# A change to a kernel

A Trainium2 kernel in Tile. Each change is traced through the code before it is run; then its result is given, and at the end why.

## The inputs

From the reference program:

~~~python
D_MODEL = 1024
BATCH = 1
SEQ = 256
DEPTH = 1
HEAD_DIM = 64
N_HEADS_A = 8
N_KV_A = 2
GQA_GROUP = N_HEADS_A // N_KV_A
N_HEADS_B = 8
WIDTH_A = N_HEADS_A * HEAD_DIM
WIDTH_B = N_HEADS_B * HEAD_DIM
KV_WIDTH_A = N_KV_A * HEAD_DIM
IN_WIDTH = WIDTH_A + 2 * KV_WIDTH_A + 3 * WIDTH_B
D_FF = 2816
CONV_WIDTH = 3
GRID_W = 64
ROPE_THETA = 10000.0
ROPE_AXIS_DIM = HEAD_DIM // 2
Q_BLOCK = 128
DIL_BLOCK = 64
DILATED_PATTERNS = ((128, 1), (512, 4), (2048, 16))
NORM_EPS = 1e-6
NEG_INF = -1e30
DEPTH_2 = 2
CTX_LEN = 256
ATT_HEADS = 8
ATT_HEAD_DIM = 64
ATT_QK_DIM = ATT_HEADS * 2 * ATT_HEAD_DIM
ATT_V_DIM = ATT_HEADS * 2 * ATT_HEAD_DIM
ROPE_BASE = 10000.0
ROPE_PAIRS = ATT_HEAD_DIM // 4
SSD_D_INNER = 2 * D_MODEL
SSD_HEAD_DIM = 64
SSD_HEADS = SSD_D_INNER // SSD_HEAD_DIM
SSD_GROUPS = 8
SSD_STATE = 128
SSD_CONV = 5
SSD_CHUNK = 128
SSD_CONV_DIM = SSD_D_INNER + 2 * SSD_GROUPS * SSD_STATE
D_FF_2 = 4 * D_MODEL
N_BRANCH = 2
N_MOD = 6
_drawn_inputs = setup_inputs
def setup_inputs(seed=0):
    out = dict(first_inputs(seed))
    for name, value in second_inputs(seed + 1).items():
        if name != "x":
            out[name + "_2"] = value
    return out
def setup_inputs(seed=0):
    import zlib
    import numpy as np
    out = dict(_drawn_inputs(seed))
    spreads = {}
    factors = {'conv_b': 4.52,
     'norm_mix_g_2': 4.553,
     'conv_b_2': 8.0,
     'ssd_d_2': 8.0,
     'ssd_norm_g_2': 7.683,
     'lambda_q1_2': 4.79,
     'lambda_k1_2': 8.0,
     'lambda_q2_2': 8.0,
     'lambda_k2_2': 8.0,
     'attn_subln_g_2': 8.0}
    for name, (base, spread) in spreads.items():
        noise = np.random.default_rng([zlib.crc32(name.encode()), seed]).standard_normal(out[name].shape)
        drawn = base * np.exp(spread * noise) if base else spread * noise
        out[name] = __import__('jax').numpy.asarray(drawn.astype(out[name].dtype))
    for name, factor in factors.items():
        out[name] = (out[name] * factor).astype(out[name].dtype)
    return out
~~~

## The kernel

This version passes the check below. Parts that the changes do not touch are left out, as marked.

~~~python
import math
from contextlib import ExitStack
from itertools import islice
import numpy as np
import concourse.bacc as bacc
import concourse.bass as bass
import concourse.tile as tile
from concourse import mybir
from concourse.bass_utils import run_bass_kernel_spmd
F32 = mybir.dt.float32
F32R = mybir.dt.float32r
I32 = mybir.dt.int32
# ... lines 13 to 18 left out
P = 128
# ... lines 20 to 51 left out
ROPE1 = np.arange(64).reshape(2, 2, 16).transpose(1, 0, 2).reshape(-1)
SOON = 250
CUTS = [slice(a, b) for a, b in ((0, 2), (2, 4), (4, 6), (6, 8))]
NWARM = 12
NEED_ROWS = 3
B1_STEP = [7] * 12 + [2.8] * 6
# ... lines 58 to 65 stand in the diff
    ([("ga", 0), ("ga", 1), ("ga", 2), ("ga", 3), ("gs", 0)],
     [[("ao", 0)], [("ao", 1)], [("ao", 2)], [("ao", 3)], [("gs", 1)], [], [("gs", 2)], [("gs", 3)]]),
)
class Stream:
    def __init__(self, gen, carry=False):
        self.gen, self.credit, self.carry = gen, 0, carry
    def run(self, columns):
        self.credit = columns + (self.credit if self.carry else 0)
        while self.credit > 0:
            n = next(self.gen, None)
            if n is None:
                break
            self.credit -= n
class Build:
# ... lines 80 to 82 left out
    def pool(self, name, bufs=1, space=None, reuse=None, side=None):
        kw = {} if side is None else {"side": side}
        if space is not None:
# ... lines 86 to 91 left out
        raw = self.wraw.tile([P, 8, 256], F32, tag="raw", name="raw")
# ... lines 93 to 112 left out
        raw = self.wraw.tile([P, 8, 256], F32, tag="raw", name="raw")
        nc.sync.dma_start(raw, src)
        hi = pool.tile([P, 8, 256], F32R, tag="whB", name="whB", bufs=bufs)
# ... lines 116 to 129 left out
    def mm2_g(self, outs, w, x, tok, k0=0, start=True, stop=True):
        kw = dict(skip_group_check=True)
        for k in range(8):
            xh, xl = x[0](k0 + k, tok), x[1](k0 + k, tok)
            for m in range(2):
                whi, wlo = w[m]
                self.mmul(outs[m], whi[:, k, :], xh, stop=False,
                          start=start and k == 0 and (m == 0 or outs[0].tensor is not outs[1].tensor), **kw)
# ... lines 138 to 140 left out
    def mm2(self, *args, **kw):
        for _ in self.mm2_g(*args, **kw):
            pass
    def mmA(self, *args, **kw):
        for _ in self.mmA_g(*args, **kw):
            pass
    def mmH_g(self, out, w, m, x, segs, **kw):
        for t in segs:
            yield from self.mmA_g(out[:, t], w, m, x, t, **kw)
    def mmH(self, *args, **kw):
        for _ in self.mmH_g(*args, **kw):
# ... lines 152 to 162 left out
    def mmB(self, *args, **kw):
        for _ in self.mmB_g(*args, **kw):
# ... lines 165 to 169 left out
    def soon(self):
        return self.tc.high_priority(offset=SOON)
# ... lines 172 to 180 left out
        for _ in range(3):
# ... lines 182 to 199 left out
        ps = self.psA.tile([P, 512], F32, tag="A", name="psw")
        for _ in range(n):
            self.mmul(ps[:, :P], self.one1, self.one1, start=True, stop=True)
    def rstd(self, accs, n, dim, pool, between=None, root=True):
# ... lines 204 to 230 left out
        pr = self.psC.tile([P, 512], F32, tag="C", name="psr")
# ... lines 232 to 251 left out
        self.wraw = es.enter_context(self.pool("wraw", 3))
        self.hp = es.enter_context(self.pool("hp"))
        self.dr = es.enter_context(self.pool("dr", space=DRAM))
        self.mm = es.enter_context(self.pool("mm", 3, space=PSUM))
        self.psA = es.enter_context(self.pool("psA", 2, space=PSUM))
        self.psB = es.enter_context(self.pool("psB", 1, space=PSUM))
        self.psC = es.enter_context(self.pool("psC", 1, space=PSUM))
        self.psD = es.enter_context(self.pool("psD", 1, space=PSUM))
# ... lines 260 to 292 left out
        for _ in self.ada_g(l, j, pool, (self.psD, "D")):
# ... lines 294 to 297 left out
        raw = pool.tile([P, 8, 256], F32, tag="araw", name="araw", bufs=2)
        self.nc.sync.dma_start(raw, self.a["ada"][l, i])
        return raw
    def ada_g(self, l, j, pool, psum, pend=None, raws=()):
        nc = self.nc
        raws = list(raws)
        ps = psum[0].tile([P, 512], F32, tag=psum[1], name="psada")
        for i in range(2):
            raw = raws.pop(0) if raws else self.ada_load1(l, 2 * j + i, pool)
            for kk in range(2):
                for q in range(4):
                    self.mmul(ps[32 * q:32 * q + 32, i * 256:(i + 1) * 256], self.cs[:, 2 * q + kk, :],
                                     raw[:, 2 * q + kk, :], start=kk == 0, stop=kk == 1,
                                     skip_group_check=True)
                yield 1024
        sb = pool.tile([P, 512], F32, tag="adasb", name="adasb")
        nc.scalar.copy(sb, ps)
        def later():
            pt = psum[0].tile([P, 512], F32, tag=psum[1], name="psadat")
            for i in range(4):
                self.transpose(pt[:, i * 128:(i + 1) * 128], sb[:, i * 128:(i + 1) * 128])
            m = self.mod[l][:, 4 * j:4 * j + 4, :]
            nc.vector.tensor_reduce(
                out=m, in_=pt.rearrange("p (t q r) -> p t r q", t=4, q=4)[:, :, 0:2, :], axis=AX.X, op=ADD)
            nc.vector.tensor_tensor(out=m, in0=m, in1=blast(self.vec(f"adab{l}", 4 * j, 4), 2), op=ADD)
        if pend is None:
            later()
        else:
            pend.append(later)
    def modcoef(self, l, which, g, col):
        nc = self.nc
        t = self.cp.tile([P, 8], F32, tag=f"A{which}{col}", name="Acoef")
# ... lines 330 to 332 left out
    def block1(self, xl, xc):
        nc, a = self.nc, self.a
        S = 256
        tk = slice(0, S)
        self.pin = True
        with ExitStack() as es:
            wk = es.enter_context(self.pool("b1", reuse="tile", side="right"))
            wf = es.enter_context(self.pool("wf", side="right"))
            ea = es.enter_context(ExitStack())
            wa = ea.enter_context(self.pool("b1a", reuse="tile"))
# ... lines 343 to 345 left out
            raw = self.wraw.tile([P, 8, 256], F32, tag="raw", name="raw")
            wkv = [wf.tile([P, 8, 256], F32R, tag=n, name=n, bufs=2) for n in ("whB", "wlB")]
# ... lines 348 to 350 left out
            acc = wa.tile([P, S], F32, name="sqa")
            pw = self.psC.tile([P, 512], F32, tag="C", name="psw")
            for _ in range(NWARM):
                self.mmul(pw[:, :P], self.one1, self.one1, start=True, stop=True)
            pskv = self.mm.tile([P, 512], F32, tag="mm", name="pskv")
            with self.tc.manual_schedule(engines={ENG.DVE, ENG.Activation}):
                for ks in CUTS:
# ... lines 358 to 363 left out
                    for t in range(2):
                        for _ in self.mmB_g(pskv[:, t * 256:(t + 1) * 256], wkv, hx, slice(t * 128, (t + 1) * 128),
                                            range(ks.start, ks.stop), t == 0):
                            pass
                for k in range(8):
                    if k == 0:
                        nc.scalar.activation(out=acc, in_=xl[:, k, :], func=AF.Square)
                    else:
                        sq = wa.tile([P, S], F32, tag="sq", name="sq", bufs=4)
# ... lines 373 to 376 left out
            rp = wa.tile([P, 256], F32, name="rp")
# ... lines 378 to 380 left out
            for nm, g in (("q", "qag"), ("k", "kag")):
                gc = wa.tile([P, 2, 64], F32, name="gc" + nm)
                gs = wa.tile([P, 2, 64], F32, name="gs" + nm)
# ... lines 384 to 391 left out
            qT = {nm: wa.tile([P, n, S], F32, name="T" + nm) for nm, n in (("qa", 4), ("qb", 4))}
            kT = {"ka": [wa.tile([P, 2, S], F32, name=f"Tka{i}") for i in range(2)], "kb": [xc[:, 4 * i:4 * i + 4, :] for i in range(2)]}
# ... lines 394 to 397 left out
            vA = wa.tile([P, 2, 128], F32, name="vA")
            vB = wa.tile([P, 2, 512], F32, name="vB")
            sq8 = wa.tile([P, 2, 8], F32, name="sq8")
            pend = []
            def flush():
                while pend:
                    pend.pop(0)()
# ... lines 405 to 409 left out
            def hstat(ps, n):
                sq = wa.tile([P, 2, 4, 64], F32, tag="hsq", name="hsq", bufs=2)[:, :, :n]
                nc.scalar.activation(out=sq, in_=ps, func=AF.Square)
                ms = wa.tile([P, 2, n], F32, tag=f"hms{n}", name="hms", bufs=2)
                nc.vector.tensor_reduce(out=ms, in_=sq, axis=AX.X, op=ADD)
                nc.vector.scalar_tensor_tensor(out=ms, in0=ms, scalar=1.0 / 64, in1=blast(rve, n), op0=MUL, op1=ADD)
                return self.rsqrt(ms.rearrange("p t h -> p (t h)"), wa, 2 * n, tag=f"hn{n}").rearrange("p (t h) -> p t h", t=2)
            def rope(ps, n, tab):
                gc, gs = tab
                y = wa.tile([P, 2, 4, 64], F32, tag="hy", name="hy", bufs=2)[:, :, :n]
                nc.vector.tensor_tensor(out=y, in0=ps, in1=b4(gc, n), op=MUL)
                y2 = wa.tile([P, 2, 4, 64], F32, tag="hy2", name="hy2")[:, :, :n]
                for x in range(2):
                    nc.vector.tensor_tensor(out=y2[:, :, :, 32 * x:32 * x + 32], in0=ps[:, :, :, 32 - 32 * x:64 - 32 * x],
                                            in1=b4(gs[:, :, 32 * x:32 * x + 32], n), op=MUL)
                nc.vector.tensor_tensor(out=y, in0=y, in1=y2, op=ADD)
                return y
            def products(ci):
                w = self.wloadB(a["w_in"][ci], wf, 2) if ci != 7 else w1
# ... lines 429 to 435 stand in the diff
            def turn4(y, dsts, scale=None):
                pt = self.mm.tile([P, 512], F32, tag="mm", name="ptq")
                for i in range(2):
                    for t in range(2):
                        self.transpose(pt[:, i * 256 + t * 128:i * 256 + t * 128 + 128], y[:, t, i * 128:(i + 1) * 128])
                p3 = pt.rearrange("p (i t) -> p i t", i=2)
                for rows, dst in dsts:
                    if scale is None:
# ... lines 444 to 447 left out
            def qk_g(ci, nm, q):
                ps = yield from products(ci)
                ps = ps.rearrange("p (t h d) -> p t h d", t=2, h=4)
                with self.soon():
                    y = qk_norm(ps, nm, q)
                def later():
                    js = slice(2 * q, 2 * q + 2)
                    dsts = [(slice(0, P), qT[nm][:, js, :])] if nm in qT else [(hrow[i], kT[nm][i][:, js, :]) for i in range(2)]
                    with self.soon():
                        turn4(y.rearrange("p t h d -> p t (h d)"), dsts, None if nm == "qa" else self.v1(nm + "c"))
                    ready.add((nm, q))
                pend.append(later)
            def qk_norm(ps, nm, q):
# ... lines 461 to 464 left out
                else:
                    if nm == "qb":
                        nc.vector.tensor_scalar(out=rs, in0=rs, scalar1=0.125, scalar2=None, op0=MUL)
                    y = wa.tile([P, 2, 4, 64], F32, tag="hy", name="hy", bufs=2)
                    nc.vector.tensor_tensor(out=y, in0=ps, in1=h64(rs), op=MUL)
                return y
            def v_g(ci, q):
                ps = yield from products(ci)
# ... lines 473 to 475 left out
                ready.add(("vb", q))
            def kv():
                p3 = pskv.rearrange("p (t c) -> p t c", t=2)
                for t in range(2):
                    nc.scalar.activation(out=vA[:, t, :], in_=p3[:, t, 128:], func=AF.Identity, scale=rt[:, t:t + 1])
                ps = p3[:, :, :128].rearrange("p t (h d) -> p t h d", h=2)
                rs = hstat(ps, 2)
                y = rope(ps, 2, tabs["k"])
                yd = wa.tile([P, 2, 2, 2, 64], F32, tag="hy2", name="yd")
                for i in range(2):
                    nc.vector.tensor_tensor(out=yd[:, :, :, i, :], in0=y, in1=h64(rs), op=MUL)
                pend.append(lambda: turn4(yd.rearrange("p t b i d -> p t (b i d)"), [(hrow[i], kT["ka"][i]) for i in range(2)]))
            mix = {"a": [wk.tile([P, 4, S], F32R, name="m" + n) for n in ("hi", "lo")]}
            sm, o, ss = {}, {}, {}
            for grp in "ab":
                sm[grp] = wk.tile([P, 2, 8], F32, name="sm" + grp)
                o[grp] = wk.tile([P, 2, 8, 64], F32, tag="o", name="o" + grp, bufs=2)
                ss[grp] = wk.tile([P, 2, 2], F32, name="ss" + grp)
            po = {}
            def scores(grp, h):
                j, i = h // 2, h % 2
                q_, k_ = (qT["qa"][:, j, :], kT["ka"][i][:, h // 4, :]) if grp == "a" else (qT["qb"][:, j, :], kT["kb"][i][:, j, :])
                ps = self.psA.tile([P, 512], F32, tag="A", name="pss")
                s3 = ps.rearrange("p (t k) -> p t k", t=2)
                for t in range(2):
                    self.mmul(s3[:, t, :], q_[:, t * 128:(t + 1) * 128], k_, start=True, stop=True)
                pr = wa.tile([P, 2, 256], F32, tag="pr", name="pr", bufs=3)
                mx = wa.tile([P, 2], F32, tag="mx", name="mx", bufs=3)
                if grp == "a":
                    nc.vector.tensor_reduce(out=mx, in_=s3, axis=AX.X, op=MAX, negate=True)
                    nc.vector.tensor_tensor(out=mx, in0=mx, in1=sq8[:, :, h], op=MUL)
                    src, sc = s3, [sq8[:, t, h:h + 1] for t in range(2)]
                else:
                    bt = wa.tile([P, 2, 256], F32, tag="bt", name="bt", bufs=2)
                    nc.sync.dma_start(bt, a["alibi"][h])
                    nc.vector.tensor_tensor(out=pr, in0=s3, in1=bt, op=ADD)
                    nc.vector.tensor_reduce(out=mx, in_=pr, axis=AX.X, op=MAX, negate=True)
                    src, sc = pr, [1.0, 1.0]
                for t in range(2):
                    nc.scalar.activation(out=pr[:, t, :], in_=src[:, t, :], func=AF.Exp, scale=sc[t],
                                         bias=mx[:, t:t + 1], accum_out=sm[grp][:, t, h:h + 1])
                return pr
            def turn(pr):
                pt = self.psB.tile([P, 512], F32, tag="B", name="ptp")
                for kt in range(2):
                    for t in range(2):
                        self.transpose(pt[:, kt * 256 + t * 128:kt * 256 + t * 128 + 128], pr[:, t, kt * 128:(kt + 1) * 128])
                pT = wa.tile([P, 2, 256], F32, tag="pT", name="pT", bufs=2)
                nc.scalar.copy(pT, pt.rearrange("p (a b) -> p a b", a=2))
                return pT
            def weigh(grp, h, pT):
                q, hh = h // 4, h % 4
                if hh == 0:
                    po[grp, q] = (self.psC if q == 0 else self.psD).tile([P, 512], F32, tag="CD"[q], name="po")
                ps = po[grp, q]
                for t in range(2):
                    for kt in range(2):
                        v = vA[:, kt, q * 64:(q + 1) * 64] if grp == "a" else vB[:, kt, h * 64:(h + 1) * 64]
                        self.mmul(ps[:, t * 256 + hh * 64:t * 256 + hh * 64 + 64], pT[:, kt, t * 128:(t + 1) * 128], v,
                                  start=kt == 0, stop=kt == 1, skip_group_check=True)
                if hh == 3:
                    hs = slice(4 * q, 4 * q + 4)
                    s = sm[grp][:, :, hs]
                    nc.vector.reciprocal(out=s, in_=s)
                    nc.vector.tensor_tensor(out=o[grp][:, :, hs], in0=ps.rearrange("p (t h d) -> p t h d", t=2, h=4), in1=h64(s), op=MUL)
                    for t in range(2):
                        junk = wk.tile([P, 256], F32, tag="junk", name="junk")
                        nc.scalar.activation(out=junk, in_=o[grp][:, t, hs].rearrange("p h d -> p (h d)"), func=AF.Square,
                                             accum_out=ss[grp][:, t, q:q + 1])
                if h == 7:
                    v = wk.tile([P, 2], F32, name="mv" + grp)
                    nc.vector.tensor_tensor(out=v, in0=ss[grp][:, :, 0], in1=ss[grp][:, :, 1], op=ADD)
                    nc.vector.tensor_scalar(out=v, in0=v, scalar1=1.0 / 512, scalar2=EPS, op0=MUL, op1=ADD)
                    r = self.rsqrt(v, wk, 2, tag="mr" + grp)
                    og = wk.tile([P, 512], F32, tag="og", name="og")
                    nc.sync.dma_start(og, a["oab"]["ab".index(grp)])
                    for t in range(2):
                        v = o[grp][:, t].rearrange("p h d -> p (h d)")
                        nc.vector.scalar_tensor_tensor(out=v, in0=v, scalar=r[:, t:t + 1], in1=og, op0=MUL, op1=MUL)
            def mixed(grp, parts=range(2)):
                if grp == "b":
# ... lines 557 to 563 stand in the diff
                                           o[grp][:, t].rearrange("p h d -> p (h d)")[:, (2 * i + m) * 128:(2 * i + m + 1) * 128])
                    ins = self.split(mhi[:, 2 * i:2 * i + 2], mlo[:, 2 * i:2 * i + 2], pt.rearrange("p (m t) -> p m t", m=2))
                return ins
            wo, pso = {}, {}
            def wout_g(c, half):
                if half == 0:
                    w = self.wloadB(a["w_out"][c], wf, 2)
                    wo[c] = [[v[:, :, m * 128:(m + 1) * 128] for v in w] for m in range(2)]
                    pso[c] = self.mm.tile([P, 512], F32, tag="mm", name="psx")
                for m in range(2):
                    for k in range(4 * half, 4 * half + 4):
                        whi, wlo = wo[c][m]
                        out = pso[c][:, m * 256:(m + 1) * 256]
                        xh, xl_ = [v[:, k - 4 * half, :S] for v in mix["ab"[half]]]
                        self.mmul(out, whi[:, k, :], xh, start=k == 0 and m == 0, stop=False, skip_group_check=True)
                        self.mmul(out, whi[:, k, :], xl_, start=False, stop=False, skip_group_check=True)
                        self.mmul(out, wlo[:, k, :], xh, start=False, stop=k == 7, skip_group_check=True)
                        yield 768
            def stream():
                ad = (n for j in range(NADA) for n in self.ada_g(0, j, wk, (self.mm, "mm"), pend))
                yield from v_g(7, 0)
                yield from qk_g(0, "qa", 0)
                for job in ((qk_g, 1, "qa", 1), (qk_g, 3, "qb", 0), (qk_g, 5, "kb", 0), (qk_g, 4, "qb", 1), (qk_g, 6, "kb", 1), (v_g, 8, 1)):
                    yield from job[0](*job[1:])
                    yield from islice(ad, 2)
                yield from islice(ad, 2)
                flush()
                for c in range(2):
                    yield from wout_g(c, 0)
                yield from ad
                flush()
            bg = Stream(stream(), True)
            bg.run(13 * 768)
            pn = self.psC.tile([P, 512], F32, tag="C", name="pst")
            for t in range(2):
                self.mmul(pn[:, t:t + 1], acc[:, t * 128:(t + 1) * 128], self.one1[:, :1], start=True, stop=True,
                          skip_group_check=True)
            rv = wa.tile([P, 2], F32, name="rv")
            nc.vector.tensor_scalar(out=rv, in0=pn[:, :2], scalar1=1.0 / 1024, scalar2=EPS, op0=MUL, op1=ADD)
            rve = wa.tile([P, 2], F32, name="rve")
            nc.vector.tensor_scalar(out=rve, in0=rv, scalar1=EPS, scalar2=None, op0=MUL)
            with self.soon():
                rt = self.rsqrt(rv, wa, 2, tag="rt")
                kv()
            self.ada_start(wk)
            units = [(g, h) for g in "ab" for h in range(8)]
            need = {("a", 0): [("qa", 0)], ("a", 4): [("qa", 1)], ("b", 0): [("qb", 0), ("kb", 0)], ("b", 4): [("qb", 1), ("kb", 1)]}
            n, prs, pts = len(units), {}, {}
            for i in range(n + 2):
                step = B1_STEP[i] * 256
                if i < n:
                    while not all(v in ready for v in need.get(units[i], [])):
                        bg.run(256)
                    if units[i] in need:
                        bg.credit = 0
                        bg.run(NEED_ROWS * 768)
                        bg.credit = 0
                    with self.soon():
                        prs[i] = scores(*units[i])
                bg.run(step)
                if i > 1:
                    grp, h = units[i - 2]
                    while grp == "b" and ("vb", h // 4) not in ready:
                        bg.run(256)
                    with self.soon():
                        weigh(grp, h, pts.pop(i - 2))
                bg.run(step)
# ... lines 631 to 642 stand in the diff
            with self.soon():
                ins = mixed("b")
            with self.tc.issue_after(ins):
                w2 = self.wload(a["w_out"][2])
            mx = [lambda k, t, i=i: mix["ab"[k // 4]][i][:, k % 4, t] for i in range(2)]
            ew = self.es.enter_context(ExitStack())
            wq = ew.enter_context(self.pool("sq2", reuse="tile"))
            sq_ = wq.tile([P, 2, S], F32, name="sqs")
            for c in range(4):
                if c < 2:
                    for _ in wout_g(c, 1):
# ... lines 654 to 659 left out
                else:
                    ps = self.mm.tile([P, 512], F32, tag="mm", name="psx")
                    for m in range(2):
                        if c == 3 and m == 1:
                            ps1 = self.mm.tile([P, 512], F32, tag="mm", name="psx")
# ... lines 665 to 690 left out
            pu = [self.mm.tile([P, 512], F32, tag="mm", name="psu") for _ in range(2)]
# ... lines 692 to 701 left out
        with ExitStack() as es:
# ... lines 703 to 717 left out
            pend = []
            ghi = wk.tile([P, 22, S], F32R, name="ghi")
            glo = wk.tile([P, 22, S], F32R, name="glo")
            for m in range(22):
                ys = []
                if m > 1:
                    w = self.wload(a["w_up"][m], after=after if m == 3 else ())
                    ps = self.mm.tile([P, 512], F32, tag="mm", name="psu")
                    us = [ps[:, i * 256:(i + 1) * 256] for i in range(2)]
                    if m == 2:
                        self.mm2(us, w, hx, tk)
                    else:
                        for i in range(2):
                            self.mmA(us[i], w, i, hx, tk)
                else:
                    us = [wk.tile([P, S], F32, tag=f"cy{i}", name="cu", bufs=4) for i in range(2)]
                    with self.tc.issue_after(after[1]):
                        for i in range(2):
                            nc.vector.tensor_tensor(out=us[i], in0=pu[m][:, i * 256:(i + 1) * 256], in1=rs, op=MUL)
                for i, u in enumerate(us):
                    ci = 2 * m + i
                    y = wk.tile([P, S], F32, tag=f"cy{i}", name="cy", bufs=4)
                    nc.scalar.activation(out=y, in_=u, func=AF.Identity, scale=self.v1("cw", 44 + ci, 1),
                                         bias=self.v1("cb", ci, 1))
                    nc.vector.scalar_tensor_tensor(out=y[:, 1:], in0=u[:, :S - 1], scalar=self.v1("cw", ci, 1),
                                                   in1=y[:, 1:], op0=MUL, op1=ADD)
                    nc.vector.scalar_tensor_tensor(out=y[:, :S - 1], in0=u[:, 1:], scalar=self.v1("cw", 88 + ci, 1),
# ... lines 745 to 749 left out
                while pend:
                    pend.pop()()
                if m in ADA_UP:
                    for _ in self.ada_g(0, NADA + ADA_UP.index(m), wk, (self.psD, "D"), pend):
# ... lines 754 to 758 left out
            accs, A = [], self.modcoef(0, 1, self.vec("nmix0"), 0)
            xa = wk.tile([P, 8, 256], F32, tag="araw", name="xa", bufs=2)
            for c in range(4):
                ps = [self.mm.tile([P, 512], F32, tag="mm", name=f"psd{m}") for m in range(2)]
                for k0, nk in ((0, 8), (8, 8), (16, 6)):
                    w = self.wload(a["w_down"][c, :, k0:k0 + nk, :], nk=nk)
                    for m in range(2):
                        self.mmA(ps[m][:, :S], w, m, gx, tk, nk=nk, k0=k0, start=k0 == 0, stop=k0 == 16)
                for m in range(2):
                    nc.vector.tensor_tensor(out=xl[:, 2 * c + m, :], in0=ps[m][:, :S], in1=xl[:, 2 * c + m, :], op=ADD)
                self.settle(xl[:, 2 * c:2 * c + 2, :], c, accs, lambda c: wk.tile([P, 512], F32, tag="sq" + "0113"[c], name="sqx"), xa, A)
# ... lines 770 to 776 stand in the diff
                    ad = self.ada_g(0, 11, wk, (self.psD, "D"))
                    self.run_g(ad, 2)
            first = self.lead(0, h0, accs, xa, [ad], wd)
        return h0, first
    def modulated(self, wk, x, t0, A, B, hi, lo):
        nc = self.nc
# ... lines 783 to 785 left out
        for k in range(8):
            nc.vector.tensor_scalar(out=xa[:, k, :], in0=x[:, k, :], scalar1=A[:, k:k + 1], scalar2=None, op0=MUL)
# ... lines 788 to 792 left out
    def mix_h(self, l, x, col, wk, h):
        A = self.modcoef(l, 1, self.vec(f"nmix{l}"), col)
        self.modulated(wk, x, 256 * col, A, lambda k: self.mod[l][:, k, col:col + 1], *h)
    def settle(self, x2, c, accs, tile, xa=None, A=None):
# ... lines 797 to 812 left out
        for m in range(2 if xa is not None else 0):
            k = 2 * c + m
            nc.vector.tensor_scalar(out=xa[:, k, :], in0=x2[:, m], scalar1=A[:, k:k + 1], scalar2=None, op0=MUL)
# ... lines 816 to 831 left out
    def run_g(self, g, n=99):
        for _ in islice(g, n):
            pass
    def lead_w(self, l, w):
        raw = self.wraw.tile([P, 8, 256], F32, tag="raw", name="raw")[:, :, :64]
# ... lines 837 to 839 left out
    def lead(self, l, h, accs, xa, ads, wd):
# ... lines 841 to 844 left out
        pd = self.mm.tile([P, 512], F32, tag="mm", name="psdt")
        pk = self.mm.tile([P, 512], F32, tag="mm", name="psk2")
# ... lines 847 to 851 left out
        if l == 0:
            pq = self.mm.tile([P, 512], F32, tag="mm", name="psq2")
# ... lines 854 to 859 left out
        for ad in ads:
            self.run_g(ad)
# ... lines 862 to 868 left out
    def dt_g(self, l, ps, rows, lat_only):
# ... lines 870 to 877 left out
        pt = self.psB.tile([P, 512], F32, tag="B", name="ptdt")
        for c in range(4):
            self.transpose(pt[:, c * 128:(c + 1) * 128], src[:, c * 128:(c + 1) * 128])
        pt = pt.rearrange("p (c j h) -> p c j h", c=4, j=2)
# ... lines 882 to 905 left out
        pc = self.psD.tile([P, 512], F32, tag="D", name="pscs")
# ... lines 907 to 915 left out
        pt = self.psB.tile([P, 512], F32, tag="B", name="ptcs")
# ... lines 917 to 919 left out
        pd = self.psD.tile([P, 512], F32, tag="D", name="psdec")
# ... lines 921 to 929 left out
    def attention(self, l, hx, NQ, psd, psk, psq, wq):
# ... lines 931 to 934 left out
        with ExitStack() as es:
# ... lines 936 to 968 left out
                    ps = self.mm.tile([P, 512], F32, tag="mm", name="psv2")
# ... lines 970 to 991 left out
                    ps = self.mm.tile([P, 512], F32, tag="mm", name="psk2")
# ... lines 993 to 999 left out
                    ps = self.mm.tile([P, 512], F32, tag="mm", name="psq2")
# ... lines 1001 to 1009 left out
            def products():
                for h in range(1, 8):
                    yield from qk_g(h)
                    if h < 7:
                        yield from v_g((h + 1) // 2, (h % 2,))
                for job, tags in zip(PLAN[l][0], 3 * (("khh0", "khh1"), ("klo0", "qhl0"))):
                    yield from self.fill_g(l, [job], hx, None, NQ, wk, tags)
            nu = 2 if lat_only else 4
            groups = [[0], [1]] if lat_only else [[0], [1], [2, 3]]
            head = {}
            def scores(h, us):
                if us[0] == 0:
                    head[h] = (wk.tile([P, 2, 4], F32, tag="sm", name="sm", bufs=2), wk.tile([P, 4], F32, tag="nr", name="nr", bufs=2),
                               self.psC.tile([P, 512], F32, tag="C", name="po2"))
                sm, nr, po = head[h]
                qhl, khh, klo = qk[h]
                n = len(us)
                kw = 512 // n
                pr = []
                for c in range(2):
                    ps = self.psA.tile([P, 512], F32, tag="A", name="pss2")
                    pt_ = wk.tile([P, 512], F32, tag=f"pr{c}", name="pr2", bufs=2)
                    mx = wk.tile([P, 2], F32, tag=f"mx{c}", name="mx2", bufs=2)
                    for i, u in enumerate(us):
                        o, qs, kt = ps[:, i * kw:(i + 1) * kw], slice(u * 128, (u + 1) * 128), slice(512 - kw, 512)
                        self.mmul(o, qhl[c][:, qs], khh[c][:, kt], start=True, stop=False)
                        self.mmul(o, qhl[c][:, qs], klo[c][:, kt], start=False, stop=True)
                    nc.vector.tensor_reduce(out=mx[:, :n], in_=ps.rearrange("p (a b) -> p a b", a=n), axis=AX.X, op=MAX)
                    nc.vector.tensor_scalar(out=mx[:, :n], in0=mx[:, :n], scalar1=-0.125, scalar2=None, op0=MUL)
                    for i, u in enumerate(us):
                        nc.scalar.activation(out=pt_[:, i * kw:(i + 1) * kw], in_=ps[:, i * kw:(i + 1) * kw], func=AF.Exp,
                                             scale=0.125, bias=mx[:, i:i + 1], accum_out=sm[:, c, u:u + 1])
                    pr.append(pt_)
                u0, u1 = us[0], us[-1] + 1
                nc.vector.reciprocal(out=nr[:, u0:u1], in_=sm[:, 1, u0:u1])
                nc.vector.scalar_tensor_tensor(out=nr[:, u0:u1], in0=sm[:, 0, u0:u1], scalar=nlam, in1=nr[:, u0:u1],
                                               op0=MUL, op1=MUL)
                for i, u in enumerate(us):
                    sl = slice(i * kw, (i + 1) * kw)
                    nc.vector.scalar_tensor_tensor(out=pr[0][:, sl], in0=pr[1][:, sl], scalar=nr[:, u:u + 1],
                                                   in1=pr[0][:, sl], op0=MUL, op1=ADD)
                return pr[0]
            def turn(pr):
                pb = self.psB.tile([P, 512], F32, tag="B", name="ptp2")
                for i in range(4):
                    self.transpose(pb[:, i * 128:(i + 1) * 128], pr[:, i * 128:(i + 1) * 128])
                pT = wk.tile([P, 4, 128], F32, tag="pT", name="pT2", bufs=2)
                nc.scalar.copy(pT, pb.rearrange("p (a b) -> p a b", a=4))
                return pT
            def weigh(h, us, pT):
                V = Vs[h // 2][0]
                ve = slice((h % 2) * 128, (h % 2) * 128 + 128)
                po = head[h][2]
                nk = 4 // len(us)
                for i, u in enumerate(us):
                    for kt in range(nk):
                        self.mmul(po[:, u * 128:(u + 1) * 128], pT[:, i * nk + kt, :], V[:, 4 - nk + kt, ve],
                                  start=kt == 0, stop=kt == nk - 1)
            def headnorm(h):
                sm, nr, po = head[h]
                ss = wk.tile([P, 4], F32, tag="ss", name="ss", bufs=2)
                junk = wk.tile([P, 128], F32, tag="junk", name="junk")
                for u in range(nu):
                    nc.scalar.activation(out=junk, in_=po[:, u * 128:(u + 1) * 128], func=AF.Square, accum_out=ss[:, u:u + 1])
                s0 = sm[:, 0, :nu]
                nc.vector.tensor_tensor(out=nr[:, :nu], in0=s0, in1=s0, op=MUL)
                nc.vector.tensor_scalar(out=ss[:, :nu], in0=ss[:, :nu], scalar1=1.0 / 128, scalar2=None, op0=MUL)
                nc.vector.scalar_tensor_tensor(out=ss[:, :nu], in0=nr[:, :nu], scalar=EPS, in1=ss[:, :nu], op0=MUL, op1=ADD)
                rs = self.rsqrt(ss[:, :nu], wk, nu)
                o2 = wk.tile([P, 4, 128], F32, tag="o2", name="o2", bufs=2)
                nc.vector.tensor_tensor(out=o2[:, :nu, :], in0=po[:, :nu * 128].rearrange("p (u e) -> p u e", u=nu),
                                        in1=blast(rs, 128), op=MUL)
                return o2
            def headout(h, o2):
                pb = self.psD.tile([P, 512], F32, tag="D", name="pto2")
                for u in range(nu):
                    self.transpose(pb[:, u * 128:(u + 1) * 128], o2[:, u, :])
                if not lat_only or h % 2 == 0:
                    head["o"] = (self.op.tile([P, 512], F32R, tag="op", name="ahi"), self.op.tile([P, 512], F32R, tag="op", name="alo"))
                ohi, olo = head["o"]
                o = slice((h % 2) * 256, (h % 2) * 256 + 256) if lat_only else slice(0, 512)
                ahi, alo = ohi[:, o], olo[:, o]
                nc.scalar.activation(out=ahi, in_=pb[:, :NQ], func=AF.Identity, scale=gsub)
                nc.vector.scalar_tensor_tensor(out=alo, in0=pb[:, :NQ], scalar=gsub, in1=ahi.bitcast(F32), op0=MUL, op1=SUB)
                att.append((ahi, alo))
# ... lines 1095 to 1097 left out
            for _ in qk_g(0):
                pass
            for _ in v_g(0, (1, 0)):
                pass
            self.pin = True
            bg = Stream(products())
            step = (24 * 512 * 2 + 24 * NQ) / (3 * len(groups))
            units = [(h, us) for h in range(8) for us in groups]
            n, prs, pts, done = len(units), {}, {}, None
            for i in range(n + 2):
                if i < n:
# ... lines 1109 to 1132 stand in the diff
    def att_out_g(self, l, hx, att, NQ, c, wk, saved):
        nc, a = self.nc, self.a
        tq = slice(0, NQ)
        ax = (lambda k, t: att[k][0][:, t], lambda k, t: att[k][1][:, t])
        ths = []
        if saved:
# ... lines 1139 to 1142 left out
        else:
            yield from self.gate_g(l, "ga", hx, NQ, c, wk, ("th", "th"), ths, None)
        w = self.wload(a["w_ao"][l, c])
        for m in range(2):
            t = slice(m * NQ % 512, m * NQ % 512 + NQ)
            if t.start == 0:
                ps = self.mm.tile([P, 512], F32, tag="mm", name="psao")
            yield from self.mmA_g(ps[:, t], w, m, ax, tq)
            if t.stop == 512:
                th = ths.pop(0)
# ... lines 1153 to 1158 left out
    def gate_g(self, l, g, hx, NQ, c, wk, tags, ths, dst):
# ... lines 1160 to 1162 left out
        for m in range(2):
            t = slice(m * NQ % 512, m * NQ % 512 + NQ)
            if t.start == 0:
                ps = self.mm.tile([P, 512], F32, tag="mm", name="ps" + g)
            yield from self.mmA_g(ps[:, t], w, m, hx, tq)
            if t.stop == 512:
# ... lines 1169 to 1171 left out
                if dst is not None:
                    nc.scalar.dma_start(self.rows(dst, c, m, NQ), self.cols(th, NQ))
    def fill_g(self, l, jobs, hx, att, NQ, wk, tags=("th", "th")):
        for job, c in jobs:
            if job in ("o", "ao"):
                yield from self.att_out_g(l, hx, att, NQ, c, wk, job == "ao")
            else:
                yield from self.gate_g(l, job, hx, NQ, c, wk, tags, [], self.gsd if job == "gs" else self.t2d)
    def ssd(self, l, hx, NQ, att):
# ... lines 1181 to 1183 left out
        self.yd = None if lat_only else self.dr.tile([8, P, 512], F32, tag="yd", name="yd")
        ys = []
        SQ = self.ssq = self.cp.tile([P, 512], F32, tag="ssq", name="ssq")
        with ExitStack() as es:
# ... lines 1188 to 1205 left out
            def front_g(g):
# ... lines 1207 to 1209 left out
                ps = self.mm.tile([P, 512], F32, tag="mm", name="psB")
                yield from self.mmA_g(ps, w, 0, hx, slice(0, 512))
                conv(ps, 512, 16 + g, BT)
                ps = self.mm.tile([P, 512], F32, tag="mm", name="psC")
                yield from self.mmA_g(ps[:, tq], w, 1, hx, tq)
# ... lines 1215 to 1217 left out
                for j in range(2):
                    t = wk.tile([P, 512], F32, tag=f"xT{j}", name="xT", bufs=2)
                    pool, tag = (self.psA, "A") if g == 0 and j else (self.mm, "mm")
                    ps = pool.tile([P, 512], F32, tag=tag, name="psxs")
                    yield from self.mmA_g(ps, w, j, hx, slice(0, 512))
# ... lines 1223 to 1225 left out
            def z_g(g, us):
                w = self.wload(a["w_z"][l, g])
                for j in range(2):
                    t = slice(j * NQ % 512, j * NQ % 512 + NQ)
                    if t.start == 0:
                        ps = self.mm.tile([P, 512], F32, tag="mm", name="psz")
                    yield from self.mmA_g(ps[:, t], w, j, hx, tq)
                    if t.stop == 512:
# ... lines 1234 to 1236 left out
                        us.append(u)
            fronts = {}
            for _ in front_g(0):
                pass
            def products(g, us):
                if g < 7:
                    yield from front_g(g + 1)
                yield from z_g(g, us)
                yield from self.fill_g(l, PLAN[l][1][g], hx, att, NQ, wk)
                if g == 7:
                    self.so = [self.so_g(l, ys, NQ, 0, 0)]
                    for _ in range(6):
                        yield next(self.so[0][1])
            self.pin = True
            nch = 2 if lat_only else 4
            for g in range(8):
                us = []
                bg = Stream(products(g, us))
# ... lines 1255 to 1263 stand in the diff
                Bt = wk.tile([P, 4, 128], F32, tag="Bt", name="Bt", bufs=1)
                nc.scalar.copy(Bt, pb.rearrange("p (c n) -> p c n", c=4))
                pcb = self.psC.tile([P, 512], F32, tag="C", name="pscb")
                for c in range(nch):
                    ck = slice(c * 128, (c + 1) * 128)
                    self.mmul(pcb[:, ck], BT[:, ck], CT[:, ck], start=True, stop=True)
                bg.run(step)
# ... lines 1271 to 1276 left out
                for c2 in range(2):
# ... lines 1278 to 1286 left out
                    bg.run(step)
# ... lines 1288 to 1293 left out
                def state(xw, c, d0, d1, ps=None, stop=True):
                    start = ps is None
                    if start:
                        ps = self.psD.tile([P, 512], F32, tag="D", name="psst")
# ... lines 1298 to 1300 left out
                def advance(ps, c, d, h):
                    t = wk.tile([P, 4, 64], F32, tag="hst", name="hst", bufs=7)
                    src = ps[:, d * 256:(d + 1) * 256].rearrange("p (h e) -> p h e", h=4)
                    if h is None:
# ... lines 1305 to 1335 left out
                def output(c, E, R):
                    if c % 2 == 0 or not lat_only:
                        py_[0] = self.psA.tile([P, 512], F32, tag="A", name="psy").rearrange("p (j t) -> p j t", j=2)
                    py = py_[0]
                    for j in range(2):
                        ops = [(xd[c][:, 0], E[:, 1])] + [(hin[d, c], R[:, d]) for d in range(2) if hin[d, c] is not None]
# ... lines 1342 to 1352 left out
                order = (2, 3, 0, 1)[4 - nch:]
                ready = {}
                xw = wx(2, 0, 2)
                bg.run(step)
# ... lines 1357 to 1363 left out
                bg.run(step)
# ... lines 1365 to 1424 left out
            ps = [(self.psA if c == 1 and j else self.mm).tile([P, 512], F32, tag="A" if c == 1 and j else "mm", name="psso")
                  for j in range(NQ // 256)]
# ... lines 1427 to 1434 left out
    def merge_mlp(self, l, hx, ys, NQ, xsrc, es_x, es_op):
# ... lines 1436 to 1443 left out
        with ExitStack() as es:
# ... lines 1445 to 1499 left out
            A = [self.modcoef(l, 4, self.vec(f"nmlp{l}"), col) for col in cols]
            B = lambda col, k, n=1: self.mod[l][:, 24 + k:24 + k + n, col]
# ... lines 1502 to 1514 left out
                ps = self.mm.tile([P, 512], F32, tag="mm", name="pso")
# ... lines 1516 to 1544 left out
        with ExitStack() as es:
# ... lines 1546 to 1554 left out
                ps = self.mm.tile([P, 512], F32, tag="mm", name="psm1")
# ... lines 1556 to 1573 left out
                        ps = self.mm.tile([P, 512], F32, tag="mm", name="psm1")
# ... lines 1575 to 1591 left out
                        ps = self.mm.tile([P, 512], F32, tag="mm", name="psm2")
# ... lines 1593 to 1607 left out
            if last:
                pss = [[self.mm.tile([P, 512], F32, tag="mm", name="psm1") for m in range(2)],
                       [self.psA.tile([P, 512], F32, tag="A", name="psm1") for m in range(2)]]
# ... lines 1611 to 1618 left out
            else:
                up1(0, ctx, w1[0])
                ad = self.ada_g(1, 0, ar, (self.psD, "D"), raws=[self.ada_load1(1, 0, ar)])
# ... lines 1622 to 1632 left out
            if not last:
# ... lines 1634 to 1637 left out
                ad = self.ada_g(1, 11, ar, (self.psD, "D"))
# ... lines 1639 to 1655 left out
    def layer(self, l, xs, h, first, es_x, es_new):
        nc = self.nc
        NQ = 512 if l == 0 else 256
# ... lines 1659 to 1672 left out
    def run(self):
        nc, a = self.nc, self.a
        self.setup()
        ex = ExitStack()
        xp = ex.enter_context(self.pool("x0", side="right"))
        xl = xp.tile([P, 8, 256], F32, name="xl")
        self.vb1 = xp.tile([P, B1_N], F32, name="vb1")
        nc.scalar.dma_start(self.vb1, a["vb1"])
        xc = xp.tile([P, 8, 256], F32, name="xc")
        h, first = self.block1(xl, xc)
        ex1 = ExitStack()
        xs, h, first = self.layer(0, [xl, xc], h, first, ex, ex1)
        if self.stop == "l0":
            nc.sync.dma_start(a["out"], xs[0])
            nc.sync.dma_start(a["outc"], xs[1])
            ex1.close()
            return
        ex2 = ExitStack()
        self.layer(1, xs, h, first, ex1, ex2)
        ex2.close()
# ... lines 1693 to 1696 left out
    b1 = np.zeros((P, B1_N), np.float32)
# ... lines 1698 to 1809 left out
~~~

## The check

Each version is built for the chip and then run in the instruction-level simulator with its race detector on. The run must end, and the outputs must be finite and agree with the reference within bounds. A version can fail by a data race, a semaphore race, a deadlock, NaN or inf, wrong values, a read of memory that it has not written, or a refusal by the build. The simulator fills memory that was never written with NaN and refuses most reads of bytes that still belong to an earlier tile. Tile gives a tile its slot at its first write; tiles of one tag take their slots in the order in which the code first writes them, while other ready work may be reordered; a deadlock over slots is found when the kernel is built. The race detector takes semaphore waits and drains, with what follows from them, as order. Queue order serves between TensorE's matmuls and transposes, except in the row-tile case below; on another engine it does not order a compute instruction's write after an earlier compute instruction's read, whatever the distance. It also counts as data races, when nothing orders them, two engines on one PSUM bank and 32-partition quadrant, reads included; two matmuls from different row tiles of one tiling mode into one bank and quadrant; and two Pool instructions in which different Q7 cores both read or both write the same 16 partitions, the cores being counted from each operand's start partition. A wait on an engine's compute instruction covers its earlier compute instructions. Most reads of SBUF or PSUM bytes last written under another tensor's name are refused, padding included.

## Change 1, to the kernel above

~~~diff
--- before.py
+++ after.py
@@ -58,8 +58,8 @@
 FL = (4, 6)
 U0, U1 = 6, 4
 AF_K = 5
-NADA = 4
-ADA_UP = (8, 10, 12, 15, 18)
+NADA = 5
+ADA_UP = (8, 11, 14, 17)
 DT_STEP = (1, 3, 4, 5, 6, 7, 8)
 PLAN = (
     ([("gs", 0), ("gs", 1), ("gs", 2)], [[("o", 0)], [("o", 1)], [("o", 2)], [("o", 3)], [], [], [], [("gs", 3)]]),
@@ -429,7 +429,7 @@
                 ps = self.mm.tile([P, 512], F32, tag="mm", name="psqk")
                 for t in range(2):
                     for i, n in enumerate(self.mmB_g(ps[:, t * 256:(t + 1) * 256], w, hx, slice(t * 128, (t + 1) * 128))):
-                        if t == 1 and i in FL and ci != 7 and pend:
+                        if t == 1 and i in FL and ci not in (7, 0) and pend:
                             pend.pop(0)()
                         yield n
                 return ps
@@ -557,7 +557,7 @@
                     mix["b"] = [self.hp.tile([P, 8, 512], F32R, tag="h" + n, name="m" + n) for n in ("hi", "lo")]
                 mhi, mlo = [v[:, :, :S] for v in mix[grp]]
                 for i in parts:
-                    pt = (self.mm if grp == "a" else self.psA).tile([P, 512], F32, tag="mm" if grp == "a" else "A", name="ptm")
+                    pt = self.psA.tile([P, 512], F32, tag="A", name="ptm")
                     for m in range(2):
                         for t in range(2):
                             self.transpose(pt[:, m * 256 + t * 128:m * 256 + t * 128 + 128],
@@ -631,12 +631,9 @@
                 with self.soon():
                     if 0 < i <= n:
                         pts[i - 1] = turn(prs.pop(i - 1))
-                    if i == 11:
-                        mixed("a", (0,))
+                    if i in (11, 12):
+                        mixed("a", (i - 11,))
                 bg.run(step)
-                if i == 11:
-                    with self.soon():
-                        mixed("a", (1,))
             ea.close()
             self.whl = self.es.enter_context(self.pool("whl", 4, reuse="tile"))
             bg.run(1e9)
@@ -770,7 +767,7 @@
                 while pend:
                     pend.pop()()
                 if c < 2:
-                    for _ in self.ada_g(0, NADA + 5 + c, wk, (self.psD, "D"), pend):
+                    for _ in self.ada_g(0, NADA + len(ADA_UP) + c, wk, (self.psD, "D"), pend):
                         pass
                 elif c == 2:
                     wd = self.lead_w(0, wk.tile([P, 8, 128], F32R, name="wdt"))
@@ -1109,24 +1106,28 @@
                     h, us = units[i]
                     while h not in qk:
                         bg.run(256)
-                    prs[i] = scores(h, us)
+                    with self.soon():
+                        prs[i] = scores(h, us)
                 if i in DT_STEP:
                     next(dt, None)
                 bg.run(step)
-                if done is not None:
-                    headout(*done)
-                    done = None
-                if i > 1:
-                    h, us = units[i - 2]
-                    weigh(h, us, pts.pop(i - 2))
-                    if us[-1] == nu - 1:
-                        done = (h, headnorm(h))
+                with self.soon():
+                    if done is not None:
+                        headout(*done)
+                        done = None
+                    if i > 1:
+                        h, us = units[i - 2]
+                        weigh(h, us, pts.pop(i - 2))
+                        if us[-1] == nu - 1:
+                            done = (h, headnorm(h))
                 bg.run(step)
-                if 0 < i <= n:
-                    pts[i - 1] = turn(prs.pop(i - 1))
+                with self.soon():
+                    if 0 < i <= n:
+                        pts[i - 1] = turn(prs.pop(i - 1))
                 bg.run(step)
             bg.run(2 * step)
-            headout(*done)
+            with self.soon():
+                headout(*done)
             bg.run(1e9)
             self.pin = False
         return att
@@ -1255,9 +1256,9 @@
                 total = 48 * NQ + (24 * (1536 + NQ) if g < 7 else 0) + 48 * NQ * sum(2 if j == "o" else 1 for j, _ in PLAN[l][1][g])
                 if g == 7:
                     total += 36 * NQ
-                step = total / (9 + 2 * nch)
+                step = total / ((9 if g else 11) + 2 * nch)
                 BT, CT, xT = fronts.pop(g)
-                bg.run(step)
+                bg.run(step if g else 3 * step)
                 pb = self.psB.tile([P, 512], F32, tag="B", name="ptB")
                 for c in range(4):
                     self.transpose(pb[:, c * 128:(c + 1) * 128], BT[:, c * 128:(c + 1) * 128])
~~~

### Trace

1. The hunks in order.
- Constants: `NADA` 4→5, `ADA_UP` five entries→four. This sets which `ada_g` jobs run in block1's stream (tags "mm", "adasb", "araw") and which run in the MLP loop on psD.
- `products`: `ci not in (7, 0)` moves when `pend` is popped.
- `mixed`: `ptm` for group a moves from "mm" (3 slots) to "A" (2 slots).
- Unit loop: part 0 of `mixed("a")` stays at i=11, part 1 moves to i=12.
- Down loop: index `NADA + len(ADA_UP) + c`.
- Attention: `self.soon()` around scores, headout, weigh and turn.
- ssd: for g=0, a smaller `step` and a first run of three steps.

2. Ada indices. The stream does j=0..4. The up loop does 5+0..5+3 = 5..8. The down loop does 5+4+c = 9, 10, and then comes the literal 11. All twelve run once, as before (4+5=9). Closed.

3. Does the later pop of ka's `turn4` break something? `kv()` runs after 13 yields, inside `v_g(7, 0)`, and appends ka's turn. Formerly ci=0 popped it at t=1, i=4. Now ci=1 pops ka at i=4 and qa0 at i=6. `ready.add(("qa", 0))` therefore still follows ka's turn, and scores for unit 0 come after both.

4. `yd` sits in tag "hy2", one slot because `wa` comes from `pool("b1a", reuse="tile")` with `bufs=1`. qa0's `rope` writes `y2` in the same tag, now before ka's turn in the code. The wait is y2 → release of yd → ka's transposes → a free mm slot. The mm order is pskv, ps7, ps0, ps1, ptq(ka), ptq(qa0). ps1 takes pskv's slot and ptq(ka) takes ps7's. Neither release needs y2, and PE work ahead of the turn is only qk_g(1)'s products. No cycle; closed.

5. Can `wout_g(c, 0)` read `mix["a"]` k=2,3 before part 1 writes them? Take 768 columns per k in `mmB_g` (its body is left out, but `13 * 768` and `NEED_ROWS * 768` agree). A job is 16*768 = 12288. Before the first wout yield there are 8*12288 + 14*1024 = 112640 columns.
- i=0: qa0 is ready at the 47th product yield. Then 2304 more gives the 48th plus two ada yields: 38912.
- i=0..3 add 4*5376, target 60416, reached 60928. i=4 sets credit 0 and adds 2304: 63232.
- i=4..7: target 84736, reached 84992. i=8: 87296.
- i=8..11: target 108800, reached 109568 (ada yield 11).
- i=12: run 2304 covers ada yields 12, 13, 14: 112640, credit 0.
- i=12 step is 716.8. The first run emits k=0 (credit -51.2) and the second emits k=1 (665.6 → -102.4). Then part 1 is emitted, and k=2 comes after it.
Part 0, emitted at i=11, wrote k=0,1. The margin is one yield, but the order holds. Closed by the count.

6. `ptm` in "A": scores(12)'s `pss` is read by DVE, and its release needs nothing of `ptm`. The `split` reads `ptm` and frees it. Closed.

7. The stream's tail with the fifth ada. Each `ada_g` yields four times. Fourteen yields are taken by the islice calls: j=0, 1, 2 complete and two yields of j=3. Resuming for the thirteenth appends j=2's `later`. `flush()` runs it, so the pending list is empty.

8. Next come `wout_g(0, 0)` and `wout_g(1, 0)`. They write `pso[0]` and `pso[1]`, tag "mm", and both stay live until `wout_g(c, 1)` after the unit loop. Then `yield from ad` resumes: j=3's two last yields, `nc.scalar.copy(sb, ps)` (sb3), `pend.append(later)`. Formerly the generator ended there and `flush()` turned sb3 using the slot j=3's psada had left.

9. Now j=4 starts inside the same `yield from ad`, with no pop between. First writes in "mm" are: psada3, psadat2, pso0, pso1, psada4, psadat3, psadat4. `self.pool("mm", 3, space=PSUM)` has three slots. Once psada4 is written they hold pso0, pso1 and psada4.

10. Question: can psada4 be freed? Its reader is the copy into sb4, `pool.tile([P, 512], F32, tag="adasb", name="adasb")` with no `bufs`. The pool is `wk`, `self.pool("b1", reuse="tile", side="right")`, and `def pool(self, name, bufs=1` gives one slot. sb3 holds it until `later` of j=3 transposes it. Those transposes write psadat3, which needs an "mm" slot. So psada4 → sb4 → sb3's release → psadat3 → a slot out of pso0, pso1, psada4.

11. Could pso0 or pso1 come free instead? That needs `wout_g(0, 1)`, whose matmuls are issued after `bg.run(1e9)` and `mixed("b")`, hence after j=3's transposes in the code. `self.pin = True` is in force for block1. Its meaning is in left-out lines. If it keeps TensorE in code order, the cycle is complete. If TensorE may run later ready work, the second halves might pass ahead, since mixed("b") uses "A" and `mix["b"]` lies in `hp`. The use of the flag over the hand-interleaved phases suggests an order pin, but the printed lines do not settle it.

12. Does an earlier pair of adas have the same trouble? j=0's `later` is appended after ci=5 and popped in ci=4's products, before j=1's copy. j=1's is popped in ci=8. j=2's is flushed before wout. Only j=3 and j=4 run back to back. Up-loop adas use `(self.psD, "D")` and each `later` is popped in the next round.

13. Attention's `soon` blocks change priority only; dependencies on psA, psC, psD and `pr` remain tracked. The ssd step: for g=0 the divisor grows by 2 and the first run takes 2 extra steps, so total columns match. `us` is filled by the same generator, and the new share puts early work no later. Closed so far as printed.

14. Weighing. The index, pop and mix timing changes hold. The fault is the slot cycle of step 10: pso0 and pso1 take two mm slots, psada4 the third, while sb4 waits for sb3 and sb3 for psadat3. It would be found at build as a slot deadlock. Only free reordering of the second half of pso0 or pso1 on TensorE would escape it. A deadlock is the forecast.

Verdict before the run: it deadlocks (chance of passing: 33 in 100).

### Result

The version deadlocked.

~~~text
DeadlockException: Deadlock detected!
Tile whB_1653 (needed by I-1655, InstTensorCopy from kernel.py::168) is waiting for a slot of tag 'whB' (without tag= or offset=, a tile's tag is its name) of pool 'wf' (bufs=2); all of that tag's slots are held by whB_1348, whB_1450.
Tile raw_1760 (needed by I-1761, InstDMACopy from kernel.py::93) is waiting for a slot of tag 'raw' (without tag= or offset=, a tile's tag is its name) of pool 'wraw' (bufs=3); all of that tag's slots are held by raw_1613, raw_1651, raw_1659.
Tile psadat_1583 (needed by I-1584, InstMatmult from kernel.py::270) is waiting for a slot of tag 'mm' of pool 'mm' (bufs=3); all of that tag's slots are held by psada_1560, psx_1354, psx_1456.
Tile adasb_1581 (needed by I-1582, InstTensorCopy from kernel.py::314) is waiting for a slot of tag 'adasb' (without tag= or offset=, a tile's tag is its name) of pool 'b1' (bufs=1); all of that tag's slots are held by adasb_1558.
If the tiles on a line above must be live at the same time, raise bufs= for their tag or give some of them another tag.
  line 1805, in kernel: with tile.TileContext(nc) as tc:
~~~

## Trying a fix

Step 10 already found this fault, and the message confirms it. `psadat_1583`, the turn of j=3, needs an "mm" slot, but `psada_1560` of j=4 and the two `pso` tiles, `psx_1354` and `psx_1456`, hold all three. `adasb_1581` waits for `adasb_1558`, which only that turn frees. The whB and raw lines likely follow behind. A repair must turn j=3 before j=4's first write.

~~~diff
--- before.py
+++ after.py
@@ -581,5 +581,5 @@
                         yield 768
             def stream():
-                ad = (n for j in range(NADA) for n in self.ada_g(0, j, wk, (self.mm, "mm"), pend))
+                ad = (n for j in range(NADA) for n in self.ada_g(0, j, wk, (self.mm, "mm"), pend if j < 3 else None))
                 yield from v_g(7, 0)
                 yield from qk_g(0, "qa", 0)
~~~

With no list passed, j=3 calls `later()` right after its copy: psadat3 takes psada3's slot, its reduce frees that slot for psada4, and sb3 is free for sb4. Jobs 0 to 2 keep their deferred pops, and the column count of step 5 is unchanged. The up and down loops already pop between their jobs on psD. What remains is a fault hidden behind the first, in the attention priorities or the earlier g=1 front in ssd; a pass is likelier. Chance of passing: 75 in 100.

The patched version passed the check.

The run confirms that turning j=3 at once breaks the cycle; it was not run on a chip. The patch cures the fault but gives up deferral for jobs 3 and 4. The first try's "must turn j=3 before j=4's first write" is too strong: a second "adasb" slot, if SBUF had room for it, would let j=4's copy free psada4 for psadat3. The literal 3 does not follow `NADA`. No run tested the attention or ssd hunk alone.

## Why change 1 failed

The deciding rule is that a PSUM slot is given at a tile's first write and comes free only after its last use, read or write, here the read by a copy into a tag with one slot. The limits come from `self.pool("mm", 3, space=PSUM)` and the default `bufs=1` of `wk`. Before the change `ad` ended at j=3, so `flush()` could turn it in the slot that psada3 had left, with no later job to take it.

On a chip. The build stops while the instructions are being ordered, so no program exists and nothing reaches a chip.

The trace in hindsight. The forecast was right, by the real cause. Step 10 decided it, on the first-write order of step 9.

Recounted and holding in step 5: 14 ada yields before the output products, 38912, 63232, 84992, 87296, 109568 and 112640 columns, and two output yields before part 1 of `mixed("a")`. The 768-column yields of `mmB_g` rest on a left-out body, and step 13 took the ssd column balance largely on left-out lines.

Step 11 left open whether TensorE might pass ahead, since the use of `self.pin` is left out. The first run settles that the two `psx` stayed held. Step 4's doubt about "hy2" appears nowhere in the message, and the patched version passed with that tag as it was.

To carry over. When one more accumulate, copy and deferred-transpose job is added to a background generator, list which PSUM slots long-lived partial sums hold where the generator is drained, and check that each deferred transpose can get a slot before the next job needs the single staging slot.
